# A change to a kernel

A Trainium2 kernel in raw Bass. Each change is traced through the code before it is run; then its result is given, and at the end why.

## The inputs

From the reference program:

~~~python
D_MODEL = 1024
BATCH = 1
SEQ = 1024
DEPTH = 1
DEC_BATCH = 8
DEC_SEQ = 8
PAST_LEN = 8192
PAGE_SIZE = 128
MIX_WIDTH = D_MODEL
WIDTH_A = MIX_WIDTH // 2
WIDTH_B = MIX_WIDTH - WIDTH_A
CHUNK = 128
HEADS_A = 8
HEAD_DIM_A = WIDTH_A // HEADS_A
POOL_WINDOWS = (2, 4, 8, 16)
POOL_GROUPS = len(POOL_WINDOWS)
POOL_GROUP_DIM = WIDTH_B // POOL_GROUPS
POOL_HIST = max(POOL_WINDOWS) - 1
PROJ_WIDTH = 2 * WIDTH_A + WIDTH_B
N_MEM = 256
X_HEADS = 4
X_HEAD_DIM = D_MODEL // X_HEADS
N_EXPERT_GROUPS = 4
EXPERTS_PER_GROUP = 4
N_EXPERTS = N_EXPERT_GROUPS * EXPERTS_PER_GROUP
TOP_K_INNER = 2
D_EXPERT = D_MODEL // 4
EPS = 1e-6
kernel_name = "hymba_gmlp_pool_hmoe_step"
~~~

The reference program's inputs, by name, type and shape:

~~~text
x_prompt: float32 [1, 1024, 1024]
x_sample: float32 [8, 8, 1024]
cache_mem_k: float32 [1, 8, 256, 4, 256]
cache_mem_v: float32 [1, 8, 256, 4, 256]
state_pool: float32 [1, 8, 15, 512]
mem_prompt: float32 [1, 256, 1024]
g_mix: float32 [1, 1024]
w_in: float32 [1, 1024, 1536]
g_v: float32 [1, 512]
w_s: float32 [1, 8, 128, 128]
b_s: float32 [1, 8, 128]
w_pool: float32 [1, 4, 128, 128]
s_pool: float32 [1, 512]
w_out: float32 [1, 1024, 1024]
g_mem: float32 [1024]
g_xattn: float32 [1, 1024]
w_xq: float32 [1, 1024, 1024]
w_xk: float32 [1, 1024, 1024]
w_xv: float32 [1, 1024, 1024]
w_xo: float32 [1, 1024, 1024]
g_ffn: float32 [1, 1024]
w_group: float32 [1, 1024, 4]
b_group: float32 [1, 4]
w_router: float32 [1, 1024, 16]
b_router: float32 [1, 16]
w_gate: float32 [1, 16, 1024, 256]
w_up: float32 [1, 16, 1024, 256]
w_down: float32 [1, 16, 256, 1024]
g_final: float32 [1024]
~~~

## The kernel

This version passes the check below. Parts that the changes do not touch are left out, as marked.

~~~python
from contextlib import ExitStack
import numpy as np
import concourse.bass as bass
from concourse import mybir
F32 = mybir.dt.float32
I32 = mybir.dt.int32
BF16 = mybir.dt.bfloat16
F32R = mybir.dt.float32r
ALU = mybir.AluOpType
ACT = mybir.ActivationFunctionType
AX_X = mybir.AxisListType.X
ds = bass.ds
P = 128
D = 1024
KC = D // P
# ... lines 16 to 18 left out
NT = SEQ // P + 1
TS = NT - 1
WA = 512
HA, DHA = 8, 64
# ... lines 23 to 26 left out
MC = NM // P
XH, XD = 4, 256
DC = XD // P
EG, EE = 4, 4
NE = EG * EE
FE = 256
FC = FE // P
EPS = 1e-6
PAIRS = 2 * (SEQ + ROWS_S)
NTILE = (PAIRS + NE * (P - 1)) // P
MIN_TILES = -(-PAIRS // P)
NL2 = EG + NE
# ... lines 39 to 45 stand in the diff
NCST = 4 + NT + NTAB + NE + P + 2 * NT
WHOLE = 1.5 * 2 ** 23
KB = 1024
X_AT = 182 * KB + 768
# ... lines 50 to 87 left out
def bcast(ap, n):
    return ap.rearrange("p (a o) -> p a o", o=1).to_broadcast([ap.shape[0], ap.shape[1], n])
def bcast4(ap, n):
    return ap.rearrange("p a (b o) -> p a b o", o=1).to_broadcast([ap.shape[0], ap.shape[1], ap.shape[2], n])
def front_stage(nc, io, keep, base, x1_dram, kt_dram, vt_dram):
    sem = Sems(nc, keep["all"], "f")
    def at(n, s, kb, d=F32):
        return nc.alloc_sbuf_tensor_at("f_" + n, s, d, offset=base + int(kb * KB))
    ps, ident, nhalf, gcol = keep["ps"], keep["ident"], keep["nhalf"], keep["gcol"]
# ... lines 97 to 103 left out
    W = 160
# ... lines 105 to 114 left out
    junk, junkv = at("junk", [P, D], W + 52, BF16), at("junkv", [P, WA], W + 54, BF16)
    mixed = at("mixed", [P, WA], W + 55)
    bias = at("bias", [P, 2, HA], W + 57)
    st = at("st", [P, 24], W + 57.25)
# ... lines 119 to 126 left out
    c_ld, m_ld, wk0_ld, win_ld = sem("c_ld"), sem("m_ld", MC), sem("wk0_ld", 2), sem("win_ld", 3)
    rg_ld, x_ld, mix_ld, band_ld = sem("rg_ld", 2), sem("x_ld", 3), sem("mix_ld"), sem("band_ld")
    rhi_ok, rlo_ok, whi_ok, wlo_ok = (sem(n) for n in ("rhi_ok", "rlo_ok", "whi_ok", "wlo_ok"))
    const_ok, kv_ps, nat_ok, kT_ps, kT_ok = (sem(n) for n in ("const_ok", "kv_ps", "nat_ok", "kT_ps", "kT_ok"))
    k_st, v_st, kT_st, vT_ps, vT_ok = sem("k_st"), sem("v_st", 2), sem("kT_st"), sem("vT_ps"), sem("vT_ok")
    (sq_ok, r_ok, tr_ps, hTh_ok, hT_ok, v_ps, z_ps, u_ps, vg_ok, vsq_ok, vr_ok, v_ok, z_ok,
     u_ok, pool_ps, mix_ps, mixed_ok, poolT_ok, a_ok, y_ps, aT_ps, yh_ok, ah_ok, y_ok, aT_ok, out_ps, x1_ok) = (
        sem(n) for n in ("sq_ok", "r_ok", "tr_ps", "hTh_ok", "hT_ok", "v_ps", "z_ps",
                         "u_ps", "vg_ok", "vsq_ok", "vr_ok", "v_ok", "z_ok", "u_ok", "pool_ps", "mix_ps", "mixed_ok",
                         "poolT_ok", "a_ok", "y_ps", "aT_ps", "yh_ok", "ah_ok", "y_ok", "aT_ok", "out_ps", "x1_ok"))
    x1_st, cv_st, smp_st = sem("x1_st", 3), sem("cv_st"), sem("smp_st")
    WIN = (1, 2, 0)
    ORD = [TS] + list(range(TS))
# ... lines 140 to 143 left out
    def sp_program(sp, start_attention):
# ... lines 145 to 219 left out
    def pool_program(pool):
        pool.memset(ident[:, :], 0.0).then_inc(const_ok, 1)
        pool.memset(nhalf[:, :], -0.5).then_inc(const_ok, 1)
        pool.wait_ge(const_ok, 2)
        pool.affine_select(out=ident[:, :], in_=ident[:, :], compare_op=ALU.not_equal, fill=1.0, base=0,
                           pattern=[[-1, P]], channel_multiplier=1).then_inc(const_ok, 1)
        def rms(c, n, width, ok):
            pool.tensor_scalar(st[:, c + 1:c + 2], st[:, c:c + 1], 1.0 / width, EPS, ALU.mult, ALU.add).then_inc(ok, 1)
            pool.wait_ge(ok, 2 * n + 1)
            pool.tensor_tensor(st[:, c + 2:c + 3], st[:, c + 1:c + 2], nhalf[:, :], ALU.pow).then_inc(ok, 1)
        for m in range(MC):
            pool.wait_ge(sq_ok, m + 1)
            rms(4 * m, m, D, r_ok)
        def x_rms(s):
            pool.wait_ge(sq_ok, MC + s + 1)
            if s >= 2:
                pool.wait_ge(vg_ok, s - 1)
                pool.wait_ge(z_ok, s - 1)
                pool.wait_ge(u_ok, s - 1)
            rms(8 + 4 * (s % 2), MC + s, D, r_ok)
        x_rms(0)
        pool.wait_ge(mix_ld, 16 * 9)
        pool.affine_select(out=wsTs[:, :, :], in_=wsTs[:, :, :], compare_op=ALU.is_ge, fill=0.0, base=0,
                           pattern=[[0, HA], [1, ROWS_S]], channel_multiplier=-1).then_inc(const_ok, 1)
        pool.tensor_tensor(w_pool[:, :, :].rearrange("p g n -> p (g n)"), w_pool[:, :, :].rearrange("p g n -> p (g n)"),
                           mixed[:, :], ALU.mult).then_inc(const_ok, 1)
        pool.affine_select(out=wsT[:, :, :], in_=wsT[:, :, :], compare_op=ALU.is_ge, fill=0.0, base=0,
                           pattern=[[0, HA], [1, P]], channel_multiplier=-1).then_inc(const_ok, 1)
        for s in range(NT):
            if s + 1 < NT:
                x_rms(s + 1)
            pool.wait_ge(vsq_ok, s + 1)
            if s >= 1:
                pool.wait_ge(v_ok, s)
            rms(16, s, WA, vr_ok)
            if s == TS or s == 0:
                pool.wait_ge(v_ok, s + 1)
                dst = io["chunk_v_p"] if s else io["chunk_v_s"]
                pool.dma_start(dst, v[0:P if s else ROWS_S, :]).then_inc(cv_st, 16)
                pool.wait_ge(z_ok, s + 1)
                if s:
                    pool.dma_start(io["pool_p"], z[s % 2][P - HIST:P, :]).then_inc(smp_st, 16)
                else:
                    pool.dma_start(io["pool_s"][:, HIST - NL:HIST, :], z[0][0:ROWS_S, :]).then_inc(smp_st, 16)
    def act_program(act, start_attention):
# ... lines 265 to 293 left out
        def square(s):
            act.wait_ge(x_ld[s % 3], 16 * (s // 3 + 1))
            act.wait_ge(sq_ok, MC + s)
            if s >= 2:
                act.wait_ge(r_ok, 2 * (MC + s) - 2)
            act.activation(junk[:, :], xin[:, s % 3, :], ACT.Square,
                           accum_out=st[:, 8 + 4 * (s % 2):9 + 4 * (s % 2)]).then_inc(sq_ok, 1)
# ... lines 301 to 373 left out
    def dve_program(dve, start_attention):
# ... lines 375 to 460 left out
    def pe_program(pe, start_attention):
# ... lines 462 to 484 left out
        def turn(s):
            pe.wait_ge(x_ld[s % 3], 16 * (s // 3 + 1))
            pe.wait_ge(hT_ok, 2 * KC + s) if s else pe.wait_ge(kT_ok, MC)
            for c in range(KC):
                last = pe.transpose(ps[:, c // 4, c % 4 * P:(c % 4 + 1) * P], xin[:, s % 3, c * P:(c + 1) * P],
                                    ident[:, :])
            last.then_inc(tr_ps, 1)
# ... lines 492 to 537 left out
        def out(s):
            pe.wait_ge(aT_ok, s + 1)
            for h in range(2):
                if h == 0 and s >= 1:
                    pe.wait_ge(x1_ok, 2 * s - 1)
                if s == 0:
                    pe.wait_ge(rlo_ok, 4 * (5 + h))
                hi, lo = PLACE[4 + h][1:]
                last = split_product(pe, ps[:, 7 if h == 0 else 5, :],
                                     [((cTh[:, c, :], cTl[:, c, :]), (hi[:, c, :], lo[:, c, :])) for c in range(KC)])
                last.then_inc(out_ps, 1)
# ... lines 549 to 569 left out
        for s in range(NT + 1):
# ... lines 571 to 585 left out
            if s < NT:
# ... lines 587 to 591 left out
                if s >= 1:
                    pe.wait_ge(u_ok, s)
                project(s, 2, 2, u_ps)
            if s + 1 < NT:
                turn(s + 1)
# ... lines 597 to 603 stand in the diff
    F = keep["front"]
    sem = Sems(nc, keep["all"], "t")
    def at(n, s, kb, d=F32):
        return nc.alloc_sbuf_tensor_at("t_" + n, s, d, offset=base + int(kb * KB))
    X, ps, ident, nhalf = (keep[n] for n in ("x", "ps", "ident", "nhalf"))
# ... lines 609 to 623 left out
    VT = at("VT", [P, KC, NM], 210.75)
# ... lines 625 to 631 stand in the diff
    keep["attention_ld"] = [(q, 16 * 4) for q in kv_ld] + [(x_ld[0], 16 * 3), (x_ld[1], 16 * 4)]
    th_ps, hTh_ok, hT_ok, sq_ok, r_ok, zero_ok = (F[n] for n in ("tr_ps", "hTh_ok", "hT_ok", "sq_ok", "r_ok", "const_ok"))
    TH0, HT0 = MC + NT, 2 * KC + NT
    (hS_ok, qS_ps, qS_ok, qT_ps, qT_ok, fold_ps, fh_ok, fl_ok, ks_ps, max_ok, nb_ok, exp_ok, inv_ok,
     p_ok, tp_ps, pS_ok, pv_ps, oS_ok, oT_ps, oT_ok, outS_ps, sc_ps, pTh_ok, pT_ok, out_ps,
     x2_ok) = (sem(n) for n in (
# ... lines 638 to 677 left out
    def sp_program(sp):
        def load_x(t, which):
            sp.dma_start(X[:, t, :], x1_dram[t * P:(t + 1) * P, :]).then_inc(x_ld[which], 16)
# ... lines 681 to 690 left out
        for t in range(3, 7):
# ... lines 692 to 700 stand in the diff
        pool.memset(qT[:, :, :, :], 0.0).then_inc(zero_ok, 1)
        for n in range(NT):
            pool.wait_ge(sq_ok, TH0 + n + 1)
            pool.tensor_scalar(st[:, 4 * n + 1:4 * n + 2], st[:, 4 * n:4 * n + 1], 1.0 / D, EPS, ALU.mult,
                               ALU.add).then_inc(r_ok, 1)
            pool.wait_ge(r_ok, 2 * TH0 + 2 * n + 1)
            pool.tensor_tensor(st[:, 4 * n + 2:4 * n + 3], st[:, 4 * n + 1:4 * n + 2], nhalf[:, :],
                               ALU.pow).then_inc(r_ok, 1)
            if n == 0:
                pool.wait_ge(r_ok, 2 * TH0 + 2)
                pool.wait_ge(F["out_ps"], 2 * NT)
                for g in range(2):
                    rows = slice(g * ROWS_S, (g + 1) * ROWS_S)
# ... lines 714 to 726 stand in the diff
            act.wait_ge(fold_ps, k + 1)
            if k < KC:
                if k == 0:
                    act.wait_ge(zero_ok, 6 + 1)
                act.activation(WKh[:, k, :], wide(fold_bank(k)), ACT.Identity, scale=gxs[:, k:k + 1]).then_inc(fh_ok, 1)
            else:
                if k == KC + 4:
                    act.wait_ge(zero_ok, 6 + 4)
                act.copy(VWh[k - KC][:, :], wide(fold_bank(k))).then_inc(fh_ok, 1)
        def exps(k, bank, out, scale):
            act.wait_ge(nb_ok, k + 1)
            c = XH * (k % 3)
            for h in range(XH):
                last = act.activation(out[:, h * NM:(h + 1) * NM], wide(bank)[:, h * NM:(h + 1) * NM], ACT.Exp,
                                      bias=sm[:, 1, c + h:c + h + 1], scale=scale,
# ... lines 742 to 774 left out
        act.wait_ge(r_ok, 2 * TH0 + 4)
        exps(2, 2, E, st[:, 6:7])
        hi_hT(1)
        for t in range(TS + 1):
            if t >= 1:
                act.wait_ge(tp_ps, 2 + t)
                if t >= 2:
                    act.wait_ge(out_ps, 2 * (t - 1))
                act.copy(pTh[:, :, :], turned(4)).then_inc(pTh_ok, 1)
            if 1 <= t < TS:
                act.wait_ge(tp_ps, 2 + t)
                act.wait_ge(r_ok, 2 * TH0 + 2 * t + 4)
                exps(2 + t, 2, E, st[:, 4 * t + 6:4 * t + 7])
            if 1 <= t and t + 1 < TS:
# ... lines 789 to 801 stand in the diff
            if k < KC:
# ... lines 803 to 876 left out
        last.then_inc(x2_ok, 1)
        lo_hT(1)
        for t in range(TS + 1):
# ... lines 880 to 882 left out
            if 1 <= t < TS:
                maxima(2 + t, 2, (sc_ps, 2 * t + 2))
            if 1 <= t and t + 1 < TS:
# ... lines 886 to 905 stand in the diff
            pe.wait_ge(hT_ok, HT0)
            for c in range(KC):
                last = pe.transpose(ps[:, 0, c * ROWS_S:(c + 1) * ROWS_S], xS[0:ROWS_S, c * P:(c + 1) * P],
                                    ident[0:ROWS_S, 0:ROWS_S])
            last.then_inc(th_ps, 1)
        else:
            pe.wait_ge(hS_ok, 1)
            pe.wait_ge(wq_ld, 32)
            for c in range(KC):
                for g in range(2):
# ... lines 916 to 922 stand in the diff
                pe.wait_ge(F["x1_ok"], 2 * NT)
# ... lines 924 to 927 left out
            elif k == NF - 1:
                pe.wait_ge(hT_ok, HT0 + 1)
# ... lines 930 to 982 left out
        def turn(t):
            pe.wait_ge(x_ld[0 if t < 3 else 1 if t < 7 else 2], (48, 64, 16)[0 if t < 3 else 1 if t < 7 else 2])
            pe.wait_ge(hT_ok, HT0 + t) if t else pe.wait_ge(fl_ok, 14)
            for c in range(KC):
                last = pe.transpose(ps[:, c // 4, c % 4 * P:(c % 4 + 1) * P], X[:, t, c * P:(c + 1) * P], ident[:, :])
            last.then_inc(th_ps, 1)
        def scores(t, n):
            if n == 0:
                pe.wait_ge(hT_ok, HT0 + t + 1)
                pe.wait_ge(exp_ok, 2 + t) if t else pe.wait_ge(oT_ok, 1)
            split_product(pe, ps[:, 2 + n, :], [((hTh[t % 2][:, c, :], hTl[t % 2][:, c, :]), (WKh[:, c, n * 512:(n + 1) * 512],
                                                                               WKl[:, c, n * 512:(n + 1) * 512]))
                                                for c in range(KC)]).then_inc(sc_ps, 1)
# ... lines 996 to 1001 stand in the diff
        def out(t, n):
            pe.wait_ge(pT_ok, t + 1)
            if t:
                pe.wait_ge(x2_ok, 2 * t + n)
            elif n == 0:
                pe.wait_ge(x2_ok, 1)
            split_product(pe, ps[:, 6 + n, :], [((pTh[:, j, :], pTl[:, j, :]), (VWh[j][:, n * 512:(n + 1) * 512],
                                                                               VWl[j][:, n * 512:(n + 1) * 512]))
                                                for j in range(KC)]).then_inc(out_ps, 1)
# ... lines 1011 to 1044 left out
        last.then_inc(outS_ps, 1)
        pe.wait_ge(fl_ok, NF)
        turn(1)
        for t in range(TS):
            if t + 1 < TS:
                scores(t + 1, 0)
            turn_probs(t)
            if t + 1 < TS:
# ... lines 1053 to 1062 stand in the diff
        nonlocal top
        top -= -(-int(np.prod(shape[1:])) * 4 // 64) * 64
# ... lines 1065 to 1071 stand in the diff
    sb("tok", [P, NT])
    sb("pad", [P, 2])
# ... lines 1074 to 1080 stand in the diff
        sp.dma_start(dst, src).then_inc(keep["rc_ld"], 16)
    keep["routing_loads"] = len(consts)
def load_piece(sp, io, keep, n, p):
    at = n % RING * FC * D
    sp.dma_start(keep["raw"][p][:, at:at + FC * D], io["w_e"][n * P:(n + 1) * P, p * FC * D:(p + 1) * FC * D]).then_inc(
        keep["w_ld"][p], 16)
def routing_stage(nc, io, keep, base, h_dram, acc_dram):
    sem = Sems(nc, keep["all"], "r")
    X, ps, ident, nhalf, xs = (keep[n] for n in ("x", "ps", "ident", "nhalf", "xs"))
    WT, IDX, TAB, GATE = (keep[n] for n in ("wt", "idx", "tab", "gate"))
    A_ = keep["att"]
    K2 = 2 * NT
    NTHR = NT
# ... lines 1094 to 1101 stand in the diff
        size = int(np.prod(s[1:])) * (2 if d == BF16 else 4)
        t = nc.alloc_sbuf_tensor_at("r_" + n, s, d, offset=place[part])
# ... lines 1104 to 1114 stand in the diff
    HS = sb("c", "HS", [P, NT, EE])
    m = {n: sb("c", n, [P, NT]) for n in ("gmax", "gsum", "gp", "kg", "k1", "k2", "m1", "m2", "dm", "ex", "den", "rden")}
# ... lines 1117 to 1133 left out
    te, te2 = sb("b", "te", [P, NTAB, NE], BF16), nc.alloc_sbuf_tensor_at("r_te2", [P, NTAB, NE], F32, offset=base + 20 * KB)
    irow_b = sb("a", "irow_b", [P, P], BF16)
# ... lines 1136 to 1145 stand in the diff
    thr = cst[:, 4:4 + NTHR]
    c = 4 + NTHR
# ... lines 1148 to 1156 stand in the diff
            t = ORD[n]
            sp.wait_ge(A_["x2_ok"], 2 * n + 1)
            sp.dma_start(acc_dram[t * P:(t + 1) * P, :], X[:, t, :]).then_inc(keep["acc_st"], 16)
        for n in range(TS - 1):
            store(n)
        sp.wait_ge(A_["sc_ps"], 2 * TS)
        for n in range(RING):
            for p in (1, 2):
                if n:
                    sp.wait_ge(keep["w_ld"][p], 16 * n)
                load_piece(sp, io, keep, n, p)
        sp.wait_ge(A_["out_ps"], 2 * TS)
        for n in range(RING):
            if n:
                sp.wait_ge(keep["w_ld"][0], 16 * n)
            load_piece(sp, io, keep, n, 0)
        sp.wait_ge(xs_ok, NT)
# ... lines 1174 to 1239 stand in the diff
        act.wait_ge(A_ok, 1)
        act.activation(An[:, 1, :, :], A[:, :, :], ACT.Identity, scale=p1).then_inc(pA_ok, 1)
# ... lines 1242 to 1279 stand in the diff
        for n in range(NT):
            last = pe.matmul(ps[:, 6, (n + 1) * NE:(NT + 1) * NE].rearrange("p (t e) -> p t e", e=NE), ones_b[:, :],
                             Ms[:, n:n + 1, :].to_broadcast([P, NT - n, NE]), start=False, stop=(n == NT - 1))
        last.then_inc(cnt_ps, 1)
        pe.wait_ge(nA_ok, 1)
        pe.wait_ge(pA_ok, 1)
        for i in range(K2):
            pe.wait_ge(big_ok, i + 1)
            last = pe.matmul(ps[:, 7, 0:2 * NTILE].rearrange("p (a n) -> p a n", a=2), big_b[:, i, :], An[:, :, i, :],
                             start=(i == 0), stop=(i == K2 - 1))
        last.then_inc(idx_ps, 1)
    def pe_gates(pe):
        pe.wait_ge(G_ok, 1)
        for i in range(K2):
            last = pe.matmul(ps[:, 4, 0:3 * NTILE].rearrange("p (a n) -> p a n", a=3), big_b[:, i, :], G[:, :, i, :],
# ... lines 1295 to 1310 stand in the diff
            count[0] += 1
            ins.then_inc(step_ok, 1)
# ... lines 1313 to 1319 stand in the diff
        for i in range(2):
# ... lines 1321 to 1327 stand in the diff
            then(v(t4a[:, :, :], x, bcast(top, 4), ALU.is_equal))
            then(v(t4a[:, :, :], t4a[:, :, :], f4, ALU.mult))
# ... lines 1330 to 1332 left out
        v(d4[:, :, :], GL, bcast(m["gmax"][:, :], 4), ALU.subtract).then_inc(d_ok, 1)
# ... lines 1334 to 1405 left out
    def dve_tables(dve):
# ... lines 1407 to 1425 left out
        dve.wait_ge(gate_ps, 1)
        then(dve.tensor_copy(GATE[:, :], ps[:, 4, 0:NTILE]))
# ... lines 1428 to 1434 stand in the diff
        pe.matmul(out, xh, wl, start=False, stop=False)
        last = pe.matmul(out, xl, wh, start=False, stop=(n == len(pairs) - 1))
    return last
def experts_stage(nc, io, keep, h_dram, acc_dram):
    PIECE = FC * D
    assert 2 * PIECE == KC * 2 * FE
    sem = Sems(nc, keep["all"], "e")
    def at(n, s, kb, d=F32):
        return nc.alloc_sbuf_tensor_at("e_" + n, s, d, offset=keep["base"] + int(kb * KB))
    ps, ident, IDX, IDXR, IDXF, TAB, GATE, X, st = (
        keep[n] for n in ("ps", "ident", "idx", "idxr", "idxf", "tab", "gate", "x", "ast"))
    Wh, Wl, raw, w_ld = keep["Wh"], keep["Wl"], keep["raw"], keep["w_ld"]
    xTh, xTl = ([at(f"xT{n}{i}", [P, KC, P], 144 + 8 * i + (0 if n == "h" else 4), F32R) for i in range(2)] for n in "hl")
    xg, ring = keep["xg"], X[:, 0:4, :]
    aTh, aTl = (at(f"aT{n}", [P, FC, P], 176 if n == "h" else 177, F32R) for n in "hl")
    sg = at("sg", [P, FE], 178)
    nhalf = keep["nhalf"]
    done, gf = X[:, 4:4 + DONE, :], X[:, TS - 1, :]
    junk = at("junk", [P, D], 172, BF16)
    x_ld, a_ld, y_st, acc_st = sem("x_ld", XG), sem("a_ld"), sem("y_st"), keep["acc_st"]
# ... lines 1455 to 1461 stand in the diff
                         "y_ok"))
    turned = ps[:, 0:2, :].rearrange("p b (c t) -> p (b c) t", t=P)
# ... lines 1464 to 1469 left out
    def end(eng, e, row=3):
# ... lines 1471 to 1481 left out
    def sp_program(sp):
# ... lines 1483 to 1493 left out
    def pool_program(pool):
# ... lines 1495 to 1509 left out
        def scatter(j):
            pool.wait_ge(y_ok, 2 * j + 2)
            if j:
                pool.wait_ge(y_st, 16 * j)
# ... lines 1514 to 1521 stand in the diff
        def factors(j):
            c = 3 * (j % 2)
            pool.wait_ge(sq_ok, SQ0 + j + 1)
            pool.tensor_scalar(st[:, c + 1:c + 2], st[:, c:c + 1], 1.0 / D, EPS, ALU.mult, ALU.add).then_inc(r_ok, 1)
            pool.wait_ge(r_ok, 2 * SQ0 + 2 * j + 1)
            pool.tensor_tensor(st[:, c + 2:c + 3], st[:, c + 1:c + 2], nhalf[:, :], ALU.pow).then_inc(r_ok, 1)
        def finish(j, signal):
            pool.wait_ge(f_ok, j - EARLY + 1)
            if j > EARLY and signal is f_st:
                pool.wait_ge(f_st, 16 * (j - EARLY))
# ... lines 1532 to 1555 left out
    def act_program(act):
# ... lines 1557 to 1573 left out
        def square(j):
            act.wait_ge(y_ok, 2 * j + 2)
            act.wait_ge(sq_ok, SQ0 + j)
            if j >= EARLY + 2:
                act.wait_ge(f_ok, j - EARLY - 1)
            c = 3 * (j % 2)
            act.activation(junk[:, :], ring[:, j % 4, :], ACT.Square, accum_out=st[:, c:c + 1]).then_inc(sq_ok, 1)
# ... lines 1581 to 1600 left out
    def dve_program(dve, tables):
# ... lines 1602 to 1662 left out
    def pe_program(pe, gates):
        def turn(j, like):
            pe.wait_ge(x_ld[j % XG], 16 * (j // XG) + 16)
            if like >= 1:
                pe.wait_ge(xT_ok, j)
            for c in range(KC):
                last = pe.transpose(ps[:, c // 4, c % 4 * P:(c % 4 + 1) * P], xg[:, j % XG, c * P:(c + 1) * P],
                                    ident[:, :])
            last.then_inc(tr_ps, 1)
# ... lines 1672 to 1720 left out
def build(nc, io):
# ... lines 1722 to 1724 left out
    h_dram = nc.dram_tensor("h_rows", [NT * P, D], F32, kind="Internal").ap()
    acc_dram = nc.dram_tensor("acc_rows", [NT * P, D], F32, kind="Internal").ap()
    with ExitStack() as ctx:
        sb = lambda c, n, s, d=F32: c.enter_context(nc.sbuf_tensor(n, s, d))
        keep = {"all": ctx}
        keep["ps"] = ctx.enter_context(nc.psum_tensor("ps", [P, 8, 512], F32))
        keep["ident"] = sb(ctx, "ident", [P, P])
        keep["nhalf"] = sb(ctx, "nhalf", [P, 1])
        keep["gcol"] = sb(ctx, "gcol", [P, 4 * KC + NG])
        keep["ast"], keep["asm"], keep["gxs"] = sb(ctx, "ast", [P, 4 * NT]), sb(ctx, "asm", [P, 3, 3 * XH]), sb(ctx, "gxs", [P, KC])
        base = -(-nc.sbuf_base // 64) * 64
        x_at = base + X_AT
# ... lines 1737 to 1744 stand in the diff
        keep["idxr"] = nc.alloc_sbuf_tensor_at("idxr", [P, NTILE], I32, offset=x_at - 1216)
        keep["idxf"] = nc.alloc_sbuf_tensor_at("idxf", [P, NTILE], I32, offset=x_at - 1344)
        keep["tab"] = nc.alloc_sbuf_tensor_at("tab", [P, 5, NTAB], I32, offset=x_at - 1088)
        routing_buffers(nc, x_at - 1344, keep)
        keep["base"] = base
        for i, (n, d) in enumerate((("Wh", F32R), ("Wl", F32R), ("raw", F32))):
# ... lines 1751 to 1760 stand in the diff
        with nc.Block() as block:
            @block.sync
            def _(sp):
                front[0](sp, att[0][0])
                att[0][1](sp)
                route[0](sp)
                experts[0](sp)
# ... lines 1768 to 1775 stand in the diff
                front[2](act, att[2][0])
                att[2][1](act, route[2][0])
                route[2][1](act)
# ... lines 1779 to 1791 left out
def kernel(**inputs):
    import concourse.bacc as bacc
    from concourse.bass_utils import run_bass_kernel_spmd
    np_in = {k: np.asarray(v) for k, v in inputs.items()}
    nc = bacc.Bacc("TRN2", target_bir_lowering=False, num_devices=1, dynamic_dma_scratch_size=4096)
    arrays, io = {}, {}
    def give(name, a):
        a = np.ascontiguousarray(a)
        arrays["in_" + name] = a
        io[name] = nc.dram_tensor("in_" + name, a.shape, mybir.dt.from_np(a.dtype), kind="ExternalInput").ap()
# ... lines 1802 to 1811 left out
    gcol = np.concatenate([np_in[n].reshape(KC, P).T for n in ("g_mem", "g_mix", "g_xattn", "g_ffn")]
# ... lines 1813 to 1843 left out
    give("vc", vc.reshape(NB, P, 2 * D))
    give("g_ffn", np_in["g_ffn"])
    give("g_final", np_in["g_final"].reshape(1, D))
# ... lines 1847 to 1855 stand in the diff
    order = np.r_[TS, np.arange(TS)]
    give("cst", np.concatenate([np.arange(4, 0, -1), [-1], P * np.arange(1, NT), np.arange(NTAB),
                                np.diff(at, prepend=0), np.arange(P), np.tile(order, 2)]).astype(f)[None])
# ... lines 1859 to 1872 left out
        io[n] = nc.dram_tensor("out_" + n, s, F32, kind="ExternalOutput").ap().rearrange(views[n])
# ... lines 1874 to 1877 left out
~~~

## The check

Each version is built for the chip and then run in the instruction-level simulator with its race detector on. The run must end, and the outputs must be finite and agree with the reference within bounds. A version can fail by a data race, a semaphore race, a deadlock, NaN or inf, wrong values, a read of memory that it has not written, or a refusal by the build. The simulator fills memory that was never written with NaN and refuses most reads of bytes that still belong to an earlier tile.

## Change 1, to the kernel above

~~~diff
--- before.py
+++ after.py
@@ -39,7 +39,7 @@
 RING = 3
 XG = 3
 DONE = 3
-XS = 6
+XS = 2
 NLP = P // 4
 EARLY = EG
 NTAB = NTILE + 2
@@ -597,7 +597,7 @@
             if s >= 1:
                 out(s - 1)
     keep["front"] = dict(c_ld=c_ld, v_ps=v_ps, z_ps=z_ps, u_ps=u_ps, y_ps=y_ps, aT_ps=aT_ps, out_ps=out_ps, x1_ok=x1_ok, x1_st=x1_st, kT_st=kT_st, cv_st=cv_st,
-                         smp_st=smp_st, tr_ps=tr_ps, hTh_ok=hTh_ok, hT_ok=hT_ok, sq_ok=sq_ok, r_ok=r_ok, const_ok=const_ok, u_ok=u_ok, yh_ok=yh_ok, junk=junk)
+                         smp_st=smp_st, tr_ps=tr_ps, hTh_ok=hTh_ok, hT_ok=hT_ok, sq_ok=sq_ok, r_ok=r_ok, vsq_ok=vsq_ok, vr_ok=vr_ok, aT_ok=aT_ok, const_ok=const_ok, u_ok=u_ok, yh_ok=yh_ok, junk=junk)
     return sp_program, pool_program, act_program, dve_program, pe_program
 def attention_stage(nc, io, keep, base, x1_dram, kt_dram, vt_dram):
     SCALE = float(XD) ** -0.5
@@ -625,7 +625,7 @@
     hTh, hTl = ([at(f"hT{n}{i}", [P, KC, P], (160, 12)[i] + (0 if n == "h" else 4), F32R) for i in range(2)] for n in "hl")
     E = at("E", [P, D], 170)
     pTh, pTl = at("pTh", [P, KC, P], 4, F32R), at("pTl", [P, KC, P], 8, F32R)
-    junk = [at(f"junk{i}", [P, D], (170, 178)[i], BF16) for i in range(2)]
+    junk = [at(f"junk{i}", [P, D], (170, 168)[i], BF16) for i in range(2)]
     st, sm, gxs = keep["ast"], keep["asm"], keep["gxs"]
     wq_ld, wqT_ld, xS_ld, kt_ld, vt_ld, wo_ld = (sem(n) for n in ("wq_ld", "wqT_ld", "xS_ld", "kt_ld", "vt_ld", "wo_ld"))
     kv_ld, x_ld = sem("kv_ld", 4), sem("x_ld", 3)
@@ -692,9 +692,9 @@
             load_x(t, 1)
         sp.wait_ge(fold_ps, NF)
         load_x(7, 2)
-        sp.wait_ge(sq_ok, TH0 + NT)
+        sp.wait_ge(x2_ok, 1)
         load_routing_buffers(sp, io, keep)
-    def pool_program(pool):
+    def pool_program(pool, row_factors):
         pool.wait_ge(F["c_ld"], 16)
         pool.tensor_scalar(gxs[:, :], gx, SCALE, None, ALU.mult).then_inc(zero_ok, 1)
         pool.wait_ge(F["u_ps"], NT)
@@ -714,13 +714,20 @@
                     pool.wait_ge(zero_ok, 6 + 2 + g)
                     pool.tensor_copy(xS2[rows, :], xS[rows, g * 512:(g + 1) * 512]).then_inc(zero_ok, 1)
                 pool.wait_ge(zero_ok, 6 + 4)
+            if n >= 3:
+                row_factors(pool, n - 3)
+        for n in range(NT - 3, TS):
+            row_factors(pool, n)
     def act_early(act):
         act.wait_ge(xS_ld, 32)
         act.wait_ge(sq_ok, TH0)
         act.activation(F["junk"][:, :], xS[:, :], ACT.Square, accum_out=st[:, 0:1]).then_inc(sq_ok, 1)
-    def act_program(act, start_routing):
+    def act_program(act, routing):
+        row_square, row_turned, row_logits = routing
         def square(t):
             act.wait_ge(x_ld[0 if t < 3 else 1 if t < 7 else 2], (48, 64, 16)[0 if t < 3 else 1 if t < 7 else 2])
+            if t == 2:
+                act.wait_ge(outS_ps, 1)
             act.wait_ge(sq_ok, TH0 + t + 1)
             act.activation(junk[t >= 2][:, :], X[:, t, :], ACT.Square, accum_out=st[:, 4 * t + 4:4 * t + 5]).then_inc(sq_ok, 1)
         def fold_hi(k):
@@ -789,13 +796,17 @@
                 hi_hT(t + 1)
             if t + 2 < TS:
                 square(t + 2)
-            if t == TS - 1:
-                start_routing(act)
+            if t >= 1:
+                row_turned(act, t - 1)
+                row_logits(act, t - 1)
+            if t < TS:
+                row_square(act, t)
     def dve_early(dve):
         dve.wait_ge(th_ps, TH0 + 1)
         dve.tensor_tensor(hS[:, :, :], ps[:, 0, :].rearrange("p (c r) -> p c r", r=ROWS_S), bcast(gx, ROWS_S),
                           ALU.mult).then_inc(hS_ok, 1)
-    def dve_program(dve, scaled):
+    def dve_program(dve, routing):
+        scaled, listed = routing
         def fold_lo(k):
             dve.wait_ge(fh_ok, k + 1)
             b = fold_bank(k)
@@ -886,20 +897,15 @@
                 lo_hT(t + 1)
             if 1 <= t < TS:
                 normalise(2 + t, E[:, :])
-            if t == TS - 1:
-                scaled(dve, 0)
-                scaled(dve, 1)
-            if t == TS:
-                for n in range(2, XS):
-                    scaled(dve, n)
             if t >= 1:
                 for h in range(2):
-                    if t == TS and h == 1:
-                        scaled(dve, XS)
-                        scaled(dve, XS + 1)
                     dve.wait_ge(out_ps, 2 * (t - 1) + h + 1)
                     x = X[:, t - 1, h * 512:(h + 1) * 512]
                     dve.tensor_tensor(x, x, ps[:, 6 + h, :], ALU.add).then_inc(x2_ok, 1)
+            if t >= 2:
+                listed(dve, t - 2)
+            if t < TS:
+                scaled(dve, t)
     def pe_early(pe, part):
         if part == 0:
             pe.wait_ge(xS_ld, 32)
@@ -916,7 +922,8 @@
                     last = pe.matmul(ps[g * ROWS_S:(g + 1) * ROWS_S, 1, :], hS[:, c, :], w_q[:, c, g * 512:(g + 1) * 512],
                                      start=(c == 0), stop=(c == KC - 1))
             last.then_inc(qS_ps, 1)
-    def pe_program(pe, turn_scaled):
+    def pe_program(pe, routing):
+        row_turn, row_logits, row_list = routing
         def fold(k):
             b = fold_bank(k)
             if k == 0:
@@ -996,6 +1003,10 @@
         def turn_probs(t):
             pe.wait_ge(p_ok, 3 + t)
             pe.wait_ge(pT_ok, t) if t else pe.wait_ge(oT_ok, 2)
+            if t:
+                pe.wait_ge(keep["lgT_ok"], t)
+            if t >= 2:
+                pe.wait_ge(keep["lgS_ok"], t - 1)
             for j in range(KC):
                 last = pe.transpose(ps[:, 4 + j // 4, j % 4 * P:(j % 4 + 1) * P], E[:, j * P:(j + 1) * P], ident[:, :])
             last.then_inc(tp_ps, 1)
@@ -1053,10 +1064,12 @@
                 scores(t + 1, 1)
             if t + 2 < TS:
                 turn(t + 2)
-            if t == TS - 1:
-                turn_scaled(pe, 0)
-            for n in range(2):
-                out(t, n)
+            out(t, 0)
+            row_turn(pe, t)
+            out(t, 1)
+            row_logits(pe, t)
+            if t:
+                row_list(pe, t - 1)
     return ((sp_early, sp_program), pool_program, (act_early, act_program), (dve_early, dve_program), (pe_early, pe_program))
 def routing_buffers(nc, top, keep):
     def sb(name, shape):
@@ -1065,7 +1078,7 @@
         keep[name] = nc.alloc_sbuf_tensor_at("r_" + name, shape, F32, offset=top)
     sb("gffn", [P, D])
     sb("wr", [P, KC, NLP])
-    sb("bcol", [P, 1])
+    sb("brow", [P, NL2])
     sb("stack", [P, NL2])
     sb("before", [P, P])
     sb("cst", [P, NCST])
@@ -1074,7 +1087,7 @@
     keep["rc_ld"] = Sems(nc, keep["all"], "r")("c_ld")
 def load_routing_buffers(sp, io, keep):
     consts = [(keep["gffn"][:, :], io["g_ffn"].to_broadcast([P, D])), (keep["wr"][:, :, :], io["w_r"]),
-              (keep["bcol"][:, :], io["b_r"]), (keep["stack"][:, :], io["stack"]), (keep["before"][:, :], io["before"]),
+              (keep["brow"][:, :], io["b_r"].to_broadcast([P, NL2])), (keep["stack"][:, :], io["stack"]), (keep["before"][:, :], io["before"]),
               (keep["cst"][:, :], io["cst"].to_broadcast([P, NCST])), (keep["tok"][:, :], io["tok"]),
               (keep["pad"][:, :], io["pad"])]
     for dst, src in consts:
@@ -1094,8 +1107,8 @@
     LATER = 16.0
     IDXR, IDXF = keep["idxr"], keep["idxf"]
     ORD = [TS] + list(range(TS))
-    gffn, wr, bcol, stack, before, cst, tok, pad, c_ld = (
-        keep[n] for n in ("gffn", "wr", "bcol", "stack", "before", "cst", "tok", "pad", "rc_ld"))
+    gffn, wr, brow, stack, before, cst, tok, pad, c_ld = (
+        keep[n] for n in ("gffn", "wr", "brow", "stack", "before", "cst", "tok", "pad", "rc_ld"))
     place = {"a": base + 144 * KB, "b": base + 32 * KB, "c": base + 56 * KB}
     upto = {"a": base + 160 * KB, "b": base + 48 * KB, "c": base + 72 * KB}
     def sb(part, n, s, d=F32):
@@ -1104,11 +1117,12 @@
         place[part] += -(-size // 64) * 64
         assert place[part] <= upto[part]
         return t
-    hT = [nc.alloc_sbuf_tensor_at(f"r_hT{i}", [P, KC, P], F32, offset=base + (12 + 4 * i) * KB) for i in range(2)]
-    lgT = sb("a", "lgT", [P, NT, P])
+    hT = nc.alloc_sbuf_tensor_at("r_hT", [P, KC, P], F32, offset=base)
+    lgT = [nc.alloc_sbuf_tensor_at(f"r_lgT{i}", [P, P], F32, offset=base + 28 * KB + 512 * i) for i in range(2)]
+    lgS = nc.alloc_sbuf_tensor_at("r_lgS", [P, NT, NL2], F32, offset=base + 29 * KB)
+    st = nc.alloc_sbuf_tensor_at("r_st", [P, 4 * NT], F32, offset=base + 30 * KB - 256)
+    junk = nc.alloc_sbuf_tensor_at("r_junk", [P, D], BF16, offset=base + 30 * KB)
     ones_b, before_b = sb("a", "ones_b", [P, P], BF16), sb("a", "before_b", [P, P], BF16)
-    junk = sb("a", "junk", [P, D], BF16)
-    st = sb("a", "st", [P, 4 * NT])
     big_b = sb("b", "big_b", [P, K2, P], BF16)
     d4, t4a, t4b, G1, sel = (sb("c", n, [P, NT, 4]) for n in ("d4", "t4a", "t4b", "G1", "sel"))
     H = sb("c", "H", [P, 2, NT, EE])
@@ -1136,10 +1150,10 @@
     nrow_b, second = sb("a", "nrow_b", [P, K2], BF16), sb("a", "second", [P, K2])
     sec = sb("c", "sec", [P, NTILE])
     ones_ok, h_st = sem("ones_ok"), keep["h_st"]
-    sq_ok, r_ok, tr_ps, hT_ok = (keep["front"][n] for n in ("sq_ok", "r_ok", "tr_ps", "hT_ok"))
-    SQ0, HT0 = MC + 2 * NT, 2 * KC + NT + TS
-    (xs_ok, lg_ps, lgT_ok, lgt_ps, bf_ok, step_ok, d_ok, e_ok, M_ok, cnt_ps, A_ok, pA_ok, nA_ok, big_ok, idx_ps, G_ok,
-     gate_ps) = (sem(n) for n in ("xs_ok", "lg_ps", "lgT_ok", "lgt_ps", "bf_ok", "step_ok", "d_ok", "e_ok", "M_ok", "cnt_ps",
+    sq_ok, r_ok, tr_ps, hT_ok, wr_ok = (keep["front"][n] for n in ("vsq_ok", "vr_ok", "aT_ps", "aT_ok", "const_ok"))
+    lgT_ok, lgS_ok = keep["lgT_ok"], keep["lgS_ok"]
+    (xs_ok, lg_ps, lgt_ps, bf_ok, step_ok, d_ok, e_ok, M_ok, cnt_ps, A_ok, pA_ok, nA_ok, big_ok, idx_ps, G_ok,
+     gate_ps) = (sem(n) for n in ("xs_ok", "lg_ps", "lgt_ps", "bf_ok", "step_ok", "d_ok", "e_ok", "M_ok", "cnt_ps",
                                   "A_ok", "pA_ok", "nA_ok", "big_ok", "idx_ps", "G_ok", "gate_ps"))
     idx_ok, routed = keep["idx_ok"], keep["routed"]
     fall4 = cst[:, 0:4]
@@ -1148,9 +1162,8 @@
     itile = cst[:, c:c + NTAB]
     c += NTAB
     moves, irow, nrow, p1 = cst[:, c:c + NE], cst[:, c + NE:c + NE + P], cst[:, c + NE + P:c + NE + P + K2], pad[:, 1:2]
-    BT = lambda n: slice(4, 6) if n % 2 else slice(0, 2)
-    logit = lambda n: ps[:, (2, 3, 6)[n % 3], 0:P]
-    lg = ps[:, 7, 0:NT * NL2].rearrange("p (t n) -> p t n", n=NL2)
+    logit, row = ps[:, 4, 0:P], ps[:, 5, 0:NL2]
+    lg = lgS[:, :, :]
     rank, total = ps[:, 6, 0:NT * NE].rearrange("p (t e) -> p t e", e=NE), ps[:, 6, NT * NE:(NT + 1) * NE]
     def sp_program(sp):
         def store(n):
@@ -1174,66 +1187,54 @@
         for n in range(TS - 1, NT):
             store(n)
         sp.wait_ge(keep["acc_st"], 16 * NT)
+        sp.wait_ge(tr_ps, 2 * NT)
         sp.dma_start(X[:, TS - 1, :], io["g_final"].to_broadcast([P, D])).then_inc(keep["front"]["c_ld"], 16)
+    def row_factors(pool, n):
+        pool.wait_ge(sq_ok, NT + n + 1)
+        pool.tensor_scalar(st[:, 4 * n + 1:4 * n + 2], st[:, 4 * n:4 * n + 1], 1.0 / D, EPS, ALU.mult, ALU.add).then_inc(
+            r_ok, 1)
+        pool.wait_ge(r_ok, 2 * NT + 2 * n + 1)
+        pool.tensor_tensor(st[:, 4 * n + 2:4 * n + 3], st[:, 4 * n + 1:4 * n + 2], nhalf[:, :], ALU.pow).then_inc(r_ok, 1)
     def pool_program(pool):
         pool.wait_ge(A_["sc_ps"], 2 * TS)
         pool.memset(ones_b[:, :], 1.0).then_inc(ones_ok, 1)
-        for n in range(NT):
-            pool.wait_ge(sq_ok, SQ0 + n + 1)
-            pool.tensor_scalar(st[:, 4 * n + 1:4 * n + 2], st[:, 4 * n:4 * n + 1], 1.0 / D, EPS, ALU.mult,
-                               ALU.add).then_inc(r_ok, 1)
-            pool.wait_ge(r_ok, 2 * SQ0 + 2 * n + 1)
-            pool.tensor_tensor(st[:, 4 * n + 2:4 * n + 3], st[:, 4 * n + 1:4 * n + 2], nhalf[:, :],
-                               ALU.pow).then_inc(r_ok, 1)
-    AHEAD = XS
-    def square(act, n):
-        act.wait_ge(sq_ok, SQ0 + n)
+        row_factors(pool, TS)
+    def row_square(act, n):
+        if n:
+            act.wait_ge(sq_ok, NT + n)
         act.wait_ge(A_["x2_ok"], 2 * n + 1)
         act.activation(junk[:, :], X[:, ORD[n], :], ACT.Square, accum_out=st[:, 4 * n:4 * n + 1]).then_inc(sq_ok, 1)
-    def act_early(act):
-        act.wait_ge(A_["sc_ps"], 2 * TS)
-        for n in range(AHEAD):
-            square(act, n)
+    def row_turned(act, n):
+        act.wait_ge(tr_ps, NT + n + 1)
+        if n >= 1:
+            act.wait_ge(lg_ps, n)
+        act.copy(hT[:, :, :], ps[:, 4:6, :].rearrange("p b (c t) -> p (b c) t", t=P)).then_inc(hT_ok, 1)
+        act.wait_ge(xs_ok, n + 1)
+        act.dma_start(h_dram[ORD[n] * P:(ORD[n] + 1) * P, :], xs[n % XS]).then_inc(h_st[n % XS], 16)
+    def row_logits(act, n):
+        act.wait_ge(lg_ps, n + 1)
+        if n >= 2:
+            act.wait_ge(lgt_ps, n - 1)
+        act.copy(lgT[n % 2][:, :], logit).then_inc(lgT_ok, 1)
     def act_program(act):
-        def copy_logits(n):
-            act.wait_ge(lg_ps, n + 1)
-            act.activation(lgT[:, n, :], logit(n), ACT.Identity, bias=bcol[:, :]).then_inc(lgT_ok, 1)
-        def store(n):
-            act.wait_ge(xs_ok, n + 1)
-            act.dma_start(h_dram[ORD[n] * P:(ORD[n] + 1) * P, :], xs[n % XS]).then_inc(h_st[n % XS][0], 16)
-        act.wait_ge(c_ld, 16 * keep["routing_loads"])
-        for n in range(3):
-            store(n)
-        square(act, XS)
-        for n in range(NT):
-            act.wait_ge(tr_ps, SQ0 + n + 1)
-            if n >= 2:
-                act.wait_ge(lg_ps, n - 1)
-            act.copy(hT[n % 2][:, :, :], ps[:, BT(n), :].rearrange("p b (c t) -> p (b c) t", t=P)).then_inc(hT_ok, 1)
-            if n == 0:
-                for q in range(3, XS):
-                    store(q)
-                square(act, XS + 1)
-                act.copy(before_b[:, :], before[:, :]).then_inc(bf_ok, 1)
-                act.copy(irow_b[:, :], irow).then_inc(bf_ok, 1)
-            if n == 1:
-                store(XS)
-                square(act, XS + 2)
-            if n == 2:
-                store(XS + 1)
-            if n == NT - 1:
-                store(XS + 2)
-            if n >= 2:
-                copy_logits(n - 2)
-        copy_logits(NT - 2)
-        copy_logits(NT - 1)
+        row_square(act, TS)
+        row_turned(act, TS)
+        act.copy(before_b[:, :], before[:, :]).then_inc(bf_ok, 1)
+        act.copy(irow_b[:, :], irow).then_inc(bf_ok, 1)
+        row_logits(act, TS)
         act.wait_ge(d_ok, 1)
         act.activation(t4b[:, :, :], d4[:, :, :], ACT.Exp).then_inc(e_ok, 1)
         act.wait_ge(A_["out_ps"], 2 * TS)
-        for q, stored in h_st[XS - 2:]:
-            act.wait_ge(q, stored + 16)
+        act.wait_ge(lg_ps, NT)
+        for q in range(XS):
+            act.wait_ge(h_st[q], 16 * len(range(q, NT, XS)))
+        act.wait_ge(lgt_ps, NT)
+        act.wait_ge(e_ok, 1)
         for p in range(2):
             act.wait_ge(keep["w_ld"][p], 16)
+            if p == 1:
+                act.wait_ge(M_ok, 1)
+                act.wait_ge(d_ok, 2)
             act.copy(keep["Wh"][p][:, 0:FC * D], keep["raw"][p][:, 0:FC * D]).then_inc(keep["hi_ok"][p], 1)
         act.wait_ge(d_ok, 2)
         act.activation(m["ex"][:, :], m["dm"][:, :], ACT.Exp).then_inc(e_ok, 1)
@@ -1242,38 +1243,35 @@
         act.activation(warm[:, :], nhalf[:, :], ACT.Silu)
         act.wait_ge(keep["w_ld"][2], 16)
         act.copy(keep["Wh"][2][:, 0:FC * D], keep["raw"][2][:, 0:FC * D]).then_inc(keep["hi_ok"][2], 1)
-    def turn(pe, n):
-        pe.wait_ge(xs_ok, n + 1)
+    def row_turn(pe, n):
+        pe.wait_ge(A_["x2_ok"], 2 * n + 1)
+        if n >= 1:
+            pe.wait_ge(hT_ok, NT + n)
+            pe.wait_ge(lgT_ok, n)
         if n >= 2:
-            pe.wait_ge(hT_ok, HT0 + n - 1)
+            pe.wait_ge(lgS_ok, n - 1)
         for c in range(KC):
-            last = pe.transpose(ps[:, BT(n).start + c // 4, c % 4 * P:(c % 4 + 1) * P], xs[n % XS][:, c * P:(c + 1) * P],
-                                ident[:, :])
+            last = pe.transpose(ps[:, 4 + c // 4, c % 4 * P:(c % 4 + 1) * P], X[:, ORD[n], c * P:(c + 1) * P], ident[:, :])
         last.then_inc(tr_ps, 1)
+    def row_logits_ps(pe, n):
+        pe.wait_ge(hT_ok, NT + n + 1)
+        if n == 0:
+            pe.wait_ge(wr_ok, 6 + 5)
+        for c in range(KC):
+            g = c % 4 * NLP
+            last = pe.matmul(logit[g:g + NLP, :], wr[:, c, :], hT[:, c, :], start=(c < 4), stop=(c >= 4))
+        last.then_inc(lg_ps, 1)
+    def row_list(pe, n):
+        pe.wait_ge(lgT_ok, n + 1)
+        if n >= 1:
+            pe.wait_ge(lgS_ok, n)
+        pe.matmul(row, lgT[n % 2][:, :], stack[:, :], start=True, stop=True).then_inc(lgt_ps, 1)
     def pe_program(pe):
-        def logits(n):
-            pe.wait_ge(hT_ok, HT0 + n + 1)
-            if n >= 3:
-                pe.wait_ge(lgT_ok, n - 2)
-            elif n == 2:
-                pe.wait_ge(A_["x2_ok"], 2 * TS + 1)
-            for c in range(KC):
-                g = c % 4 * NLP
-                last = pe.matmul(logit(n)[g:g + NLP, :], wr[:, c, :], hT[n % 2][:, c, :], start=(c < 4), stop=(c >= 4))
-            last.then_inc(lg_ps, 1)
-        def turn_logits(n):
-            pe.wait_ge(lgT_ok, n + 1)
-            pe.matmul(ps[:, 7, n * NL2:(n + 1) * NL2], lgT[:, n, :], stack[:, :], start=True, stop=True).then_inc(lgt_ps, 1)
-        pe.wait_ge(c_ld, 16 * keep["routing_loads"])
+        row_turn(pe, TS)
+        row_logits_ps(pe, TS)
+        row_list(pe, TS - 1)
+        row_list(pe, TS)
         pe.wait_ge(ones_ok, 1)
-        for n in range(1, NT):
-            turn(pe, n)
-            logits(n - 1)
-            if n >= 3:
-                turn_logits(n - 3)
-        logits(NT - 1)
-        for n in range(NT - 3, NT):
-            turn_logits(n)
         pe.wait_ge(bf_ok, 2)
         pe.wait_ge(M_ok, 1)
         pe.matmul(ps[:, 6, 0:(NT + 1) * NE], before_b[:, :], Ms[:, :, :].rearrange("p t e -> p (t e)"), start=True, stop=False)
@@ -1295,16 +1293,20 @@
                              start=(i == 0), stop=(i == K2 - 1))
         last.then_inc(gate_ps, 1)
     def scaled(dve, n):
-        dve.wait_ge(r_ok, 2 * SQ0 + 2 * n + 2)
         if n == 0:
             dve.wait_ge(c_ld, 16 * keep["routing_loads"])
-        if n == 2:
-            dve.wait_ge(A_["tp_ps"], 2 + TS)
+            gcol = keep["gcol"][:, 3 * KC:4 * KC]
+            dve.tensor_tensor(wr[:, :, :], wr[:, :, :], bcast(gcol, NLP), ALU.mult).then_inc(wr_ok, 1)
+        dve.wait_ge(r_ok, 2 * NT + 2 * n + 2)
         if n >= XS:
-            dve.wait_ge(tr_ps, SQ0 + n - XS + 1)
-            dve.wait_ge(h_st[n % XS][0], h_st[n % XS][1] + 16)
+            dve.wait_ge(h_st[n % XS], 16 * (n // XS))
         dve.scalar_tensor_tensor(out=xs[n % XS], in0=X[:, ORD[n], :], scalar=st[:, 4 * n + 2:4 * n + 3],
                                  in1=gffn[:, :], op0=ALU.mult, op1=ALU.mult).then_inc(xs_ok, 1)
+    def listed(dve, n):
+        dve.wait_ge(lgt_ps, n + 1)
+        dve.wait_ge(r_ok, 2 * NT + 2 * n + 2)
+        dve.scalar_tensor_tensor(out=lgS[:, n, :], in0=row, scalar=st[:, 4 * n + 2:4 * n + 3], in1=brow[:, :],
+                                 op0=ALU.mult, op1=ALU.add).then_inc(lgS_ok, 1)
     count = [0]
     def then_of(dve):
         def then(ins):
@@ -1313,7 +1315,9 @@
             dve.wait_ge(step_ok, count[0])
         return then
     def dve_program(dve):
-        scaled(dve, NT - 1)
+        scaled(dve, TS)
+        listed(dve, TS - 1)
+        listed(dve, TS)
         then = then_of(dve)
         v, r = dve.tensor_tensor, dve.tensor_reduce
         dve.memset(Ms[:, NT, :], 0.0)
@@ -1321,7 +1325,7 @@
             dve.memset(scan[i][:, 0:NE], 0.0)
         for k in range(2):
             then(dve.tensor_scalar(MR[:, k, :, NE], tok[:, :], -1.0, 1000.0, ALU.add, ALU.mult))
-        dve.wait_ge(lgt_ps, NT)
+        dve.wait_ge(lgS_ok, NT)
         GL, EL = lg[:, :, 0:EG], lg[:, :, EG:NL2].rearrange("p t (g e) -> p t g e", e=EE)
         f4 = fall4.rearrange("p (o n) -> p o n", o=1).to_broadcast([P, NT, 4])
         def first_of(out, x, top, km):
@@ -1428,7 +1432,8 @@
         then(v(GATE[:, :], GATE[:, :], ps[:, 4, NTILE:2 * NTILE], ALU.add))
         v(GATE[:, :], GATE[:, :], ps[:, 4, 2 * NTILE:3 * NTILE], ALU.add).then_inc(routed, 1)
         dve.wait_ge(routed, 1)
-    return sp_program, pool_program, (act_early, act_program), (scaled, dve_program, dve_tables), (turn, pe_program, pe_gates)
+    return (sp_program, (row_factors, pool_program), ((row_square, row_turned, row_logits), act_program),
+            ((scaled, listed), dve_program, dve_tables), ((row_turn, row_logits_ps, row_list), pe_program, pe_gates))
 def split_product(pe, out, pairs):
     for n, ((xh, xl), (wh, wl)) in enumerate(pairs):
         pe.matmul(out, xh, wh, start=(n == 0), stop=False)
@@ -1455,7 +1460,7 @@
     g_ld, G0 = keep["front"]["c_ld"], 16
     f_ok, f_st, end_st = sem("f_ok"), sem("f_st"), keep["end_st"]
     sq_ok, r_ok = (keep["front"][n] for n in ("sq_ok", "r_ok"))
-    SQ0 = MC + 3 * NT - EARLY
+    SQ0 = MC + 2 * NT - EARLY
     hi_ok, lo_ok, idx_ok, routed = keep["hi_ok"], sem("lo_ok", 3), keep["idx_ok"], keep["routed"]
     tr_ps, xTh_ok, xT_ok, gu_ps, sg_ok, a_ok, aT_ps, aTh_ok, aT_ok, dn_ps, y_ok = (
         sem(n) for n in ("tr_ps", "xTh_ok", "xT_ok", "gu_ps", "sg_ok", "a_ok", "aT_ps", "aTh_ok", "aT_ok", "dn_ps",
@@ -1514,8 +1519,8 @@
             pool.indirect_dma_start(acc_dram[:, :], bass.IndirectOffsetOnAxis(ap=IDXR[:, j:j + 1], axis=0),
                                     ring[:, j % 4, :], None, bounds_check=NT * P - 1, oob_is_err=False).then_inc(y_st, 16)
         pool.wait_ge(idx_ok, 1)
-        for n, (q, stored) in enumerate(keep["h_st"]):
-            pool.wait_ge(q, stored + 16 * len(range(n, NT, XS)))
+        for n, q in enumerate(keep["h_st"]):
+            pool.wait_ge(q, 16 * len(range(n, NT, XS)))
         for j in range(XG):
             fetch(j)
         pool.wait_ge(routed, 1)
@@ -1737,8 +1742,7 @@
         assert x_at + NT * D * 4 <= nc.sbuf_usable_end
         keep["x"] = nc.alloc_sbuf_tensor_at("x", [P, NT, D], F32, offset=x_at)
         keep["xg"] = nc.alloc_sbuf_tensor_at("xg", [P, XG, D], F32, offset=base + 160 * KB)
-        keep["xs"] = [keep["xg"][:, i, :] for i in range(XG)] + [
-            nc.alloc_sbuf_tensor_at(f"xs{i}", [P, D], F32, offset=base + (20 + 4 * i) * KB)[:, :] for i in range(XS - XG)]
+        keep["xs"] = [nc.alloc_sbuf_tensor_at(f"xs{i}", [P, D], F32, offset=base + (20 + 4 * i) * KB)[:, :] for i in range(XS)]
         keep["gate"] = nc.alloc_sbuf_tensor_at("gate", [P, NTILE], F32, offset=x_at - 128)
         keep["wt"] = nc.alloc_sbuf_tensor_at("wt", [P, 2, NT], F32, offset=x_at - 256)
         keep["idx"] = nc.alloc_sbuf_tensor_at("idx", [P, NTILE], I32, offset=x_at - 384)
@@ -1751,10 +1755,10 @@
             keep[n] = [nc.alloc_sbuf_tensor_at(f"{n}{p}", [P, RING * FC * D], d, offset=base + (3 * min(i, 1) + p) * 24 * KB)
                        for p in range(3)]
         sem = Sems(nc, ctx, "k")
-        keep["w_ld"], keep["hi_ok"], keep["h_st"] = sem("w_ld", 3), sem("hi_ok", 3), sem("h_st", XG)
+        keep["w_ld"], keep["hi_ok"], keep["h_st"] = sem("w_ld", 3), sem("hi_ok", 3), sem("h_st", XS)
+        keep["lgT_ok"], keep["lgS_ok"] = sem("lgT_ok"), sem("lgS_ok")
         keep["acc_st"], keep["idx_ok"], keep["routed"], keep["end_st"] = sem("acc_st"), sem("idx_ok"), sem("routed"), sem("end_st", 2)
         front = front_stage(nc, io, keep, base, x1_dram, kt_dram, vt_dram)
-        keep["h_st"] = [(q, 0) for q in keep["h_st"]] + [(q, 16 * NT // 3) for q in keep["front"]["x1_st"]]
         att = attention_stage(nc, io, keep, base, x1_dram, kt_dram, vt_dram)
         route = routing_stage(nc, io, keep, base, h_dram, acc_dram)
         experts = experts_stage(nc, io, keep, h_dram, acc_dram)
@@ -1768,8 +1772,8 @@
             @block.gpsimd
             def _(pool):
                 front[1](pool)
-                att[1](pool)
-                route[1](pool)
+                att[1](pool, route[1][0])
+                route[1][1](pool)
                 experts[1](pool)
             @block.scalar
             def _(act):
@@ -1847,9 +1851,7 @@
     w_r = np.zeros((D, NLP), f)
     w_r[:, 0:NL2] = np.concatenate([np_in["w_group"][0], np_in["w_router"][0]], axis=1)
     give("w_r", chunks(w_r))
-    b_r = np.zeros((P, 1), f)
-    b_r[0:NL2, 0] = np.concatenate([np_in["b_group"][0], np_in["b_router"][0]])
-    give("b_r", b_r)
+    give("b_r", np.concatenate([np_in["b_group"][0], np_in["b_router"][0]])[None])
     give("stack", np.tile(np.eye(NLP, dtype=f)[:, 0:NL2], (P // NLP, 1)))
     give("before", np.triu(np.ones((P, P), f), 1))
     at = np.arange(NE) % RING * FC * D
~~~

### Trace

1. Hunks in order.
 - `XS = 6`→2.
 - The front dict exports vsq_ok, vr_ok and aT_ok.
 - `junk[1]` moves from 178 to 168 KB.
 - Routing constants load after `x2_ok` 1.
 - Pool interleaves `row_factors`; ACT gets row_turned/row_logits/row_square per trip; DVE gets listed/scaled; PE gets row_turn, row_logits_ps and row_list (banks 4 and 5).
 - `turn_probs` gains lgT_ok/lgS_ok waits.
 - `bcol` becomes `brow` [P, 20].
 - hT is at 0 KB, lgT at 28, lgS at 29, st at 30 KB-256, junk at 30, xs at 20 and 24.
 - The final ACT block gets waits before the Wh copies.
 - `SQ0` in experts drops by NT. h_st becomes two plain semaphores. The host changes `b_r`.

2. Base counts of reused semaphores. `vr_ok` gets two increments per `rms(16, s, WA, vr_ok)` for NT=9 rows, so 18; routing uses `2 * NT + 2 * n + 1`, which matches. `vsq_ok` is waited as `s + 1`, so 9 in front, and row_square waits `NT + n`. `aT_ok` is waited as `s + 1` in `out`, so 9. The increments of aT_ps are left out; the offset NT matches one per row.

3. const_ok as wr_ok. The front gives ident, nhalf, select, wsTs, w_pool, wsT = 6. Attention gives gxs (7), qT memset (8), and two xS2 copies gated at 8 and 9 (9, 10). DVE's scaling of wr gives 11, and PE waits `6 + 5`. Could 11 arrive in place of the 10 that `zero_ok, 6 + 4` wants? `scaled(0)` needs c_ld, loaded after `x2_ok` 1, which comes after the sample attention that uses the copies. The counts are ordered.

4. Experts base. Front sq_ok gives MC+NT and attention NT, so routing's removal leaves MC+2NT. `SQ0 = MC + 2 * NT - EARLY` and j from EARLY agrees, as does r_ok at twice that.

5. Space. Routing buffers: 4096+1024+128+128+512+896+64+64 = 6912 B (NCST = 4+9+34+16+128+18 = 209 words, 836→896). The top is 182*1024+768-1344 = 185792, the bottom 178880. E ends at 174*1024 = 178176, so 704 B remain. The old junk[1] at 178 KB would have collided with the earlier load; at 168..170 KB it lies between hTl[0] (164..168) and E. Other attention buffers in 174..182, 20..32 and 0..4 KB are left out. What is printed: square(2) waits `outS_ps` 1, and the load waits `x2_ok` 1.
 lgS: 29*1024+9*20*4 = 30416, below st at 30464; st is 144 B and ends below 30720. No overlap.

6. PE banks 4 and 5, trip t. `turn_probs(t)` writes both; `out(t, 0)` waits `pT_ok, t + 1`, so ACT and DVE have read them before row_turn(t). Could row_turn(t) overwrite the logit or row of an earlier row? It waits `lgT_ok, n` (logit n-1 copied) and `lgS_ok, n - 1` (row n-2 read; the last issued list is n-2). row_logits_ps(t) writes bank 4 after `hT_ok, NT + n + 1`. row_list(t-1) writes bank 5 after that and after `lgS_ok, n`. The next turn_probs(t+1) waits lgT_ok t+1 and lgS_ok t; list t-1 is the latest, so lgS_ok t covers it. ACT reading bank 4 and PE or DVE using row in bank 5 are different banks, as the collision rule of the Trainium skill's PSUM page requires.

7. Logit groups. `logit[g:g+NLP, :]` are four 32-partition quadrants, start for c<4 and no start for c≥4. The same page clears bits per bank × quadrant, so the groups do not clear one another. The bank's other columns are already consumed.

8. Deadlock, t=0. PE: out(0,0), row_turn(0) on x2_ok 1, out(0,1), row_logits_ps(0) waits hT_ok 10. ACT t=0: square(2), then row_square(0). Pool n=3 handles square(2), then row_factors(0). DVE scaled(0) then gives wr_ok 11 and xs_ok 1.
 ACT t=1: tp_ps 3 from turn_probs(0); exps(3) on DVE maxima of t=1; then row_turned(0) gives hT_ok 10 before it waits xs_ok 1. row_logits(0) follows.

9. Middle trip t=4. DVE: adds for tile 3 need out_ps 8, issued in PE trip 3 ahead of row_logits_ps(3). listed(2) needs lgt_ps 3, from row_list(2), behind row_logits_ps(3), which needs hT_ok 13 from ACT trip 4. Does ACT trip 4 need something after DVE's listed(2)? exps(6) needs maxima(6), earlier in DVE trip 4; xs_ok 4 comes from DVE trip 3. No cycle. PE turn_probs(4) needs lgS_ok 3, now given. scaled(4) needs h_st[0] 32, from stores 0 and 2, issued by ACT trips 1 and 3.
 Pool at n=8 needs square(7) from ACT trip 5, then row_factors(5) needs row_square(5) of the same trip.

10. Tail. row_square(8) waits x2_ok 17; row_factors(8) follows sc_ps 16; PE row_turn(8) needs lgS_ok 7 from listed(6) in DVE t=8, given by row_list(6) in PE t=7. row_list(7) needs lgS_ok 7. row_list(8) needs lgS_ok 8 from listed(7), which follows scaled(8); h_st[0] 64 is from stores 0, 2, 4, 6, already issued. It drains.

11. lgT slots: `act.wait_ge(lgt_ps, n - 1)` frees slot n%2 once list n-2 is done. hT has one slot: `act.wait_ge(lg_ps, n)`. Each xs slot is reused only after the full count of its own h_st, one DMA in flight per semaphore.

12. Removed c_ld waits on PE and ACT. stack and wr: PE passes wr_ok 11, incremented by DVE after c_ld. before, irow and pad: ACT passed xs_ok. brow is read by DVE itself after c_ld. The removed AHEAD block carried a sc_ps wait protecting area "a"; ACT's before_b write follows `tr_ps` 18, issued by PE after all scores.

13. Wh overlays. Wh[0] 0..8 KB covers hT and pTh: `lg_ps, NT` and out_ps 16. Wh[1] 24..32 KB covers xs[1], lgT, lgS, st and junk: h_st, lgt_ps NT, M_ok with d_ok 2. Could the M_ok wait deadlock? ACT has already issued e_ok 1, and e_ok 2 is produced after d_ok 2 as before. DVE's lines between are left out, but M and dm precede ex. te2 at 20 KB covers xs[0]; ACT waits both h_st before the e_ok that releases the later weights.

14. X overwritten by g_final: `sp.wait_ge(tr_ps, 2 * NT)` adds PE's new read of X; squares and scaling are behind xs_ok NT.

15. Values and operands. r·(X·(g∘w)) + b equals the old (X·r·g)·w + b; gcol block 3 is g_ffn in chunk order. listed has one PSUM input, legal for VectorE. `brow` comes from a [1, 20] host array broadcast to [P, NL2].

16. No printed line fails. The riskiest access is row_turn into banks 4 and 5 amid the probability turns, closed by `pT_ok, t + 1` together with lgT_ok/lgS_ok. The residue is unseen attention buffers under 0..4 and 20..32 KB. The forecast is a pass.

Verdict before the run: it passes the check (chance of passing: 77 in 100).

### Result

The version passed the check. It also gave the right result on a Trainium2 chip.

## Why change 1 passed

A near version failed with a data race:

~~~text
RaceCondition: Single-core race (core 0)
WRITE(x_49) without proper synchronization with prior op READ(x_49) which is PE instruction #2936, but this WRITE is only synchronized with PE instructions through #2935. The current op is SDMA packets on HWDGE queue of SP (qSPDynamicHW) engines 0,1,2,3,4,5,6,7,8,9,10,11,12,13,14,15 (#116 on engine 0).
Prior Instruction I-12748 :  PE Matmult wait:S[k_lgS_ok]>=7 out=[dt.float32@ps_set+2048:[[4096, 128], [1, 128]]] in=[dt.float32@ident_set:[[128, 128], [1, 128]], dt.float32@x_49_set+7168:[[9216, 128], [1, 128]]] start_tensor_calc=True stop_tensor_calc=True is_transpose=True tile_size=(128, 128) tile_position=(0, 0) 
[cut]
~~~

From that version to this one:

~~~diff
--- before.py
+++ after.py
@@ -1188,4 +1188,5 @@
             store(n)
         sp.wait_ge(keep["acc_st"], 16 * NT)
+        sp.wait_ge(tr_ps, 2 * NT)
         sp.dma_start(X[:, TS - 1, :], io["g_final"].to_broadcast([P, D])).then_inc(keep["front"]["c_ld"], 16)
     def row_factors(pool, n):
~~~

The sensitive spot is the reuse of `X[:, TS - 1, :]`. `ORD[8]` is tile 7, and PE now transposes `X[:, ORD[n], ...]` where the removed `turn` transposed `xs[n % XS]`. SP later loads `g_final` over tile 7.

Its waits on `xs_ok` and `acc_st` cover DVE's scaling, the square behind it and the stores, but not PE's new read. `sp.wait_ge(tr_ps, 2 * NT)` covers that: `tr_ps` here is the front's `aT_ps`, `row_turn` increments it on its last transpose, and 18 is row 8.

The near version lacks only that line. Its message names a PE matmult with `wait:S[k_lgS_ok]>=7`, reading `x_49_set+7168` (7·1024, tile 7) and writing `ps_set+2048` (bank 4): the first transpose of `row_turn(pe, 8)`. The write was ordered only through PE #2935, likely `row_list(6)`: DVE's `listed(6)` waits for it and precedes `scaled(8)`, which raises `xs_ok` to 9.

The rule comes from the code and the message: every other engine that reads the old bytes needs a wait path to the overwriting DMA. The Trainium skill's overview says engines synchronise only through semaphores. The near version on a chip: not run.

The trace in hindsight. Step 14 decided the risky spot by naming `sp.wait_ge(tr_ps, 2 * NT)` for PE's new read of X; step 16 ranked the bank 4 and 5 turns as riskier, yet the near version's failure was the access of step 14.

Steps 6 and 8 to 10 recount correctly: `row_turn(8)` needs lgS_ok 7, and `scaled(8)` needs h_st[0] at 64.

Step 2 rested on the left-out aT_ps increments, step 5 on left-out buffer places, step 13 on left-out DVE lines. The pass shows no race, deadlock or wrong value from these in the simulator, and the separate chip run gave right results.

To carry over. When an engine is switched to read a buffer directly instead of a copy, find the later DMA that reuses that buffer and check that its waits include that engine's last read, not only the earlier readers.
